# A change to a kernel

A Trainium2 kernel in Tile for eight cores. Each change is traced through the code before it is run; then its result is given, and at the end why.

## The inputs

From the reference program:

~~~python
D_MODEL = 1024
BATCH = 1
SEQ = 512
DEPTH = 2
D_FF = ((8 * D_MODEL // 3 + 127) // 128) * 128
FFN_HALF = 0.5
N_SUB = 3
ML_HEADS = 4
ML_QK = D_MODEL // 2
ML_V = D_MODEL
ML_DK = ML_QK // ML_HEADS
ML_DV = ML_V // ML_HEADS
ML_CHUNK = 64
ML_IN = 2 * ML_QK + 2 * ML_V + 2 * ML_HEADS
MB_EXPAND = 2
MB_DI = MB_EXPAND * D_MODEL
MB_HEADDIM = 64
MB_HEADS = MB_DI // MB_HEADDIM
MB_GROUPS = 4
MB_HPG = MB_HEADS // MB_GROUPS
MB_STATE = 128
MB_CONV = 4
MB_CHUNK = 128
MB_CONV_DIM = MB_DI + 2 * MB_GROUPS * MB_STATE
MB_IN = 2 * MB_DI + 2 * MB_GROUPS * MB_STATE + MB_HEADS
N_MLSTM_LAYERS = (DEPTH + 1) // 2
N_MAMBA_LAYERS = DEPTH // 2
EPS = 1e-6
kernel_name = "hybrid_mlstm_mamba2_macaron_adaln"
_drawn_inputs = setup_float32
def setup_float32(seed: int = 0) -> dict:
    key = jax.random.key(0)
    ks = jax.random.split(key, 24)
    D = D_MODEL
    nrm = lambda k, shape, fan_in: jax.random.normal(k, shape, jnp.float32) * (fan_in ** -0.5)
    u_dt = jax.random.uniform(ks[17], (N_MAMBA_LAYERS, MB_HEADS), jnp.float32)
    dt0 = jnp.exp(u_dt * (math.log(0.1) - math.log(1e-3)) + math.log(1e-3))
    ig_b = 0.5 * jax.random.normal(ks[12], (N_MLSTM_LAYERS, ML_HEADS), jnp.float32)
    fg_b = 3.0 + 3.0 * jax.random.uniform(ks[13], (N_MLSTM_LAYERS, ML_HEADS), jnp.float32)
    return {
        "x": jax.random.normal(ks[0], (BATCH, SEQ, D), jnp.float32),
        "c": jax.random.normal(ks[1], (BATCH, D), jnp.float32),
        "ada_w": 0.5 * nrm(ks[2], (DEPTH, D, 3 * N_SUB * D), D),
        "ada_b": 0.02 * jax.random.normal(ks[3], (DEPTH, 3 * N_SUB * D), jnp.float32),
        "norm_pre": 1.0 + 0.1 * jax.random.normal(ks[4], (DEPTH, N_SUB, D), jnp.float32),
        "norm_post": 1.0 + 0.1 * jax.random.normal(ks[5], (DEPTH, N_SUB, D), jnp.float32),
        "ffn_w1": nrm(ks[6], (DEPTH, 2, D, D_FF), D),
        "ffn_w3": nrm(ks[7], (DEPTH, 2, D, D_FF), D),
        "ffn_w2": nrm(ks[8], (DEPTH, 2, D_FF, D), D_FF),
        "ml_w_in": nrm(ks[9], (N_MLSTM_LAYERS, D, ML_IN), D),
        "ml_b_gate": jnp.concatenate([ig_b, fg_b], axis=-1),
        "ml_norm_w": 1.0 + 0.1 * jax.random.normal(ks[10], (N_MLSTM_LAYERS, ML_V), jnp.float32),
        "ml_w_out": nrm(ks[11], (N_MLSTM_LAYERS, ML_V, D), ML_V),
        "mb_w_in": nrm(ks[14], (N_MAMBA_LAYERS, D, MB_IN), D),
        "mb_conv_w": nrm(ks[15], (N_MAMBA_LAYERS, MB_CONV, MB_CONV_DIM), MB_CONV),
        "mb_conv_b": 0.02 * jax.random.normal(ks[16], (N_MAMBA_LAYERS, MB_CONV_DIM), jnp.float32),
        "mb_dt_bias": dt0 + jnp.log(-jnp.expm1(-dt0)),
        "mb_A_log": jnp.log(jax.random.uniform(ks[18], (N_MAMBA_LAYERS, MB_HEADS), jnp.float32, 1.0, 16.0)),
        "mb_D": 1.0 + 0.1 * jax.random.normal(ks[19], (N_MAMBA_LAYERS, MB_HEADS), jnp.float32),
        "mb_norm_w": 1.0 + 0.1 * jax.random.normal(ks[20], (N_MAMBA_LAYERS, MB_DI), jnp.float32),
        "mb_w_out": nrm(ks[21], (N_MAMBA_LAYERS, MB_DI, D), MB_DI),
    }
def setup_float32(seed=0):
    import zlib
    import numpy as np
    out = dict(_drawn_inputs(seed))
    spreads = {}
    factors = {'mb_conv_b': 8.0, 'mb_D': 2.941}
    for name, (base, spread) in spreads.items():
        noise = np.random.default_rng([zlib.crc32(name.encode()), seed]).standard_normal(out[name].shape)
        drawn = base * np.exp(spread * noise) if base else spread * noise
        out[name] = __import__('jax').numpy.asarray(drawn.astype(out[name].dtype))
    for name, factor in factors.items():
        out[name] = (out[name] * factor).astype(out[name].dtype)
    return out
def setup_inputs():
    return {k: jnp.asarray(v).astype(jnp.bfloat16) for k, v in setup_float32(0).items()}
~~~

## The kernel

This version passes the check below. Parts that the changes do not touch are left out, as marked.

~~~python
from concourse import bass, mybir
import concourse.tile as tile
BF = mybir.dt.bfloat16
F32 = mybir.dt.float32
I32 = mybir.dt.int32
AF = mybir.ActivationFunctionType
OP = mybir.AluOpType
AX = mybir.AxisListType
ALL = [list(range(8))]
EPS = 1e-6
EPS_HI = 1.0223388671875e-3
EPS_LO = 1024 * EPS - EPS_HI
NH = 2
TOK = 512 // NH
OWN = TOK // 8
NT = TOK // 128
KF = (128, 128, 96)
# ... lines 18 to 33 left out
class Net:
    def __init__(self, tc, ins, outs, const, work, psum):
        self.tc, self.nc, self.ins, self.out = tc, tc.nc, ins, outs[0]
        self.const, self.work, self.psum = const, work, psum
        self.pid = self.nc.sync.partition_id()
    def sb(self, shape, dt, name, **kw):
        return self.const.tile(shape, dt, name=name, **kw)
    def wk(self, shape, dt, name, tag=None, **kw):
        return self.work.tile(shape, dt, name=name, tag=tag or name, **kw)
    def ps(self, shape, dt=F32, name="mm", tag=None, **kw):
        return self.psum.tile(shape, dt, name=name, tag=tag or name, **kw)
    def gate(self, dmas, inst):
        if inst is None:
            return
        for d in dmas:
            self.tc.add_manual_dep(
                d.ins,
                inst.ins.name,
                mybir.DependencyInfo(mybir.DependencyClass.Sync, mybir.DependencyReason.DATA),
                reason="paced load",
            )
# ... lines 55 to 61 left out
    def sigmoid(self, x, bias80, tag):
        nc = self.nc
        m, n = x.shape[0], x.shape[-1]
        s = self.wk([128, n], F32, tag)
        v = s[0:m, :]
        nc.scalar.activation(v, x, AF.Relu, bias=bias80[0:m, :])
        nc.scalar.activation(v, v, AF.Exp, scale=-1.0, bias=self.c80[0:m, :])
        nc.scalar.activation(v, v, AF.Ln, bias=1.0)
        nc.scalar.activation(v, v, AF.Exp, scale=-1.0)
        return v
    def consts(self):
        nc = self.nc
        self.ident = self.sb([128, 128], BF, "ident")
# ... lines 75 to 84 left out
        self.c80 = self.sb([128, 1], F32, "c80")
# ... lines 86 to 100 left out
    def load_x(self):
        nc, pid = self.nc, self.pid
# ... lines 103 to 106 left out
        pt = self.ps([128, 8, 64], BF, "xT", tag="mm")
# ... lines 108 to 114 left out
    def rows_to_cols(self, srcs, name):
        nc = self.nc
        n = sum(k for _, k in srcs)
        st = self.sb([n, 128], BF, name + "_r")
# ... lines 119 to 122 left out
        pt = self.ps([128, n], BF, name + "_p", tag="mm")
# ... lines 124 to 127 left out
    def load_small(self):
        ins, nc = self.ins, self.nc
# ... lines 130 to 134 left out
    def load_cols(self):
        ins = self.ins
# ... lines 137 to 142 left out
        t = self.sb([128, 3072], BF, f"ada{l}{s}", tag="ada", bufs=2)
        d = self.nc.sync.dma_start(out=t[:], in_=self.ins["ada_w"][l, :, s * 3072:(s + 1) * 3072])
        return t, [d]
    def mods(self, l, s, adaw):
        nc, tc = self.nc, self.tc
        pm = self.ps([128, 24], F32, "pmod", tag="sm")
        for b in range(24):
            nc.tensor.matmul(pm[:, b:b + 1], lhsT=adaw[:, b * 128:(b + 1) * 128], rhs=self.cact[:],
                             start=True, stop=True)
        mp = self.sb([128, 24], F32, f"mp{l}{s}")
        nc.vector.tensor_copy(mp[:], pm[:])
        mg = self.sb([128, 8, 24], F32, f"mg{l}{s}")
        with tc.collective(replica_groups=ALL, shared_outs=[mg[:]], sems=1, stream="m") as cc:
            inc = cc.remote_dma_broadcast_einops(mg[:], mp[:], remote_sem=cc.sems[0], repeat="R p f -> S p R f")
            cc.wait_inc(cc.sems[0], inc, acquire=[mg[:]])
        m = self.sb([128, 24], F32, f"mod{l}{s}")
        self.mod_in = nc.vector.tensor_reduce(m[:], mg[:].rearrange("p r b -> p b r"), axis=AX.X, op=OP.add)
        nc.vector.tensor_add(m[:], m[:], self.adab[l][:, s * 24:(s + 1) * 24])
        i = l * 3 + s
        gp = self.norms[:, i * 8:(i + 1) * 8]
        gq = self.norms[:, 48 + i * 8:48 + (i + 1) * 8]
        P1 = self.sb([128, 8], F32, f"P1{l}{s}")
        G = self.sb([128, 8], F32, f"G{l}{s}")
        nc.vector.scalar_tensor_tensor(P1[:], m[:, 8:16], 1.0, gp, OP.add, OP.mult)
        nc.vector.scalar_tensor_tensor(G[:], m[:, 16:24], 1.0 if s == 1 else 0.5, gq, OP.mult, OP.mult)
        return P1, m, G
    def meansq(self, p, sq, n):
        self.nc.tensor.matmul(p, lhsT=self.meanw[0:2, :], rhs=self.epsr[:, 0:n], start=True, stop=False)
# ... lines 171 to 177 stand in the diff
        sq = self.wk([128, 8, OWN], BF, f"sqx{h}")
        nc.scalar.activation(sq[:], x[:], AF.Square)
# ... lines 180 to 195 stand in the diff
        with tc.collective(replica_groups=ALL, shared_outs=[rec[:]], sems=1, stream=f"h{h}") as cc:
            inc = cc.remote_dma_broadcast_einops(rec[:], part[:], remote_sem=cc.sems[0],
# ... lines 198 to 204 stand in the diff
        y = self.wk([128, 8, OWN], F32, f"y{h}")
        pt = self.ps([128, W + OWN], F32, "ych", tag="ch")
        py = pt[:, 0:W]
        if not scaled:
            slots = [rec[:, r, :] for r in range(8)]
        else:
            rf = rec[:].rearrange("p (g e) f -> p g e f", e=2)
            s8 = self.wk([128, 4, 2 * OWN], F32, f"s8{h}")
            nc.vector.tensor_tensor(s8[:], rf[:, :, 0, W:W + 2 * OWN], rf[:, :, 1, W:W + 2 * OWN], OP.add)
            s4 = self.wk([128, 4, OWN], F32, f"s4{h}")
            nc.vector.tensor_tensor(s4[:], s8[:, :, 0:OWN], s8[:, :, OWN:2 * OWN], OP.add)
            l4 = self.wk([128, 4, OWN], F32, f"l4{h}")
            nc.scalar.activation(l4[:], s4[:], AF.Ln)
            rb = self.wk([128, 4, OWN], BF, f"rb{h}")
            nc.scalar.activation(rb[:], l4[:], AF.Exp, scale=-0.5)
            t4 = self.wk([128, 4, W], BF, f"t4{h}")
            nc.vector.tensor_tensor(t4[:], rf[:, :, 0, 0:W], rf[:, :, 1, 0:W], OP.add)
# ... lines 222 to 258 stand in the diff
        t3 = self.sb([128, 8, 352], BF, f"w3_{l}{w}", tag="w3", bufs=2)
        t2 = self.sb([128, 3, 1024], BF, f"w2_{l}{w}", tag="w2", bufs=2)
        w2 = ins["ffn_w2"][l, w]
        a = [nc.sync.dma_start(out=t1[:], in_=ins["ffn_w1"][l, w].rearrange("(c p) f -> p c f", p=128))]
# ... lines 263 to 289 stand in the diff
        hd = pid // 2
        q = self.sb([128, 8, 128], BF, "ml_q")
        k = self.sb([128, 8, 128], BF, "ml_k")
        v = self.sb([128, 8, 130], BF, "ml_v")
        o = self.sb([128, 8, 128], BF, "ml_o")
        wo = self.sb([128, 1024], BF, "ml_wo")
        gt = self.sb([128, 8, 8], BF, "ml_gt")
        bg = self.sb([128, 2], BF, "ml_bg")
        nw = self.sb([128, 1], BF, "ml_nw")
        ds = [
            nc.sync.dma_start(out=q[:], in_=w[:, :, bass.ds(hd * 128, 128)]),
            nc.sync.dma_start(out=k[:], in_=w[:, :, bass.ds(hd * 128 + 512, 128)]),
            nc.sync.dma_start(out=v[:, :, 0:128], in_=w[:, :, bass.ds(pid * 128 + 1024, 128)]),
            nc.sync.dma_start(out=v[:, :, 128:129], in_=w[:, :, bass.ds(hd + 3072, 1)]),
            nc.sync.dma_start(out=v[:, :, 129:130], in_=w[:, :, bass.ds(hd + 3076, 1)]),
            nc.sync.dma_start(out=o[:], in_=w[:, :, bass.ds(pid * 128 + 2048, 128)]),
            nc.sync.dma_start(out=wo[:], in_=ins["ml_w_out"][0]),
            nc.sync.dma_start(out=bg[:, 0:1], in_=ins["ml_b_gate"][0:1, bass.ds(hd, 1)].to_broadcast([128, 1])),
# ... lines 308 to 333 stand in the diff
            pv = self.ps([128, 130], F32, "pv", tag="mm")
            for c in range(8):
                nc.tensor.matmul(pv[:], lhsT=ha[:, c, (128 // OWN) * j:(128 // OWN) * (j + 1), :].rearrange("p r f -> p (r f)"), rhs=wv[:, c, :], start=(c == 0),
                                 stop=(c == 7))
            v = self.sb([128, 128], BF, f"v{T0 + j}")
# ... lines 339 to 346 stand in the diff
        nc.scalar.activation(ab[:], gat[:, 1, :], AF.Abs)
        nc.scalar.activation(ab[:], ab[:], AF.Exp, scale=-1.0)
        nc.scalar.activation(ab[:], ab[:], AF.Ln, bias=1.0)
        nc.vector.tensor_scalar(mn[:], gat[:, 1, :], 0.0, None, OP.min)
        nc.vector.tensor_tensor(lf[:], mn[:], ab[:], OP.subtract)
        st["lf"].append(lf)
        pF = self.ps([128, NT], F32, "pF", tag="sm")
        for j in range(NT):
            prev = [st["lf"][t // NT][:, t % NT:t % NT + 1] for t in range(T0 + j)]
            for i, l in enumerate(prev):
                nc.tensor.matmul(pF[:, j:j + 1], lhsT=self.onesf[:], rhs=l, start=(i == 0), stop=False)
            nc.tensor.matmul(pF[:, j:j + 1], lhsT=self.trif[:], rhs=lf[:, j:j + 1], start=(len(prev) == 0), stop=True)
        F = self.wk([128, NT], F32, "Fcol")
        nc.vector.tensor_copy(F[:], pF[:])
# ... lines 361 to 371 stand in the diff
        st["M"].append(M)
        em = self.wk([128, TOK], F32, "em")
        nc.vector.tensor_tensor(em[:], prow[:, 1, :], M[:], OP.add)
        nc.scalar.activation(em[:], em[:], AF.Exp, scale=-1.0)
        nc.vector.tensor_scalar(em[:], em[:], 1e15, None, OP.min)
        st["k"].append(k)
        st["v"] += vs
        pn = self.ps([128, TOK], F32, "pn", tag="acc")
        pd = self.ps([128, TOK], F32, "pden", tag="acc")
        S = T0 + NT
        for i in range(S):
# ... lines 383 to 387 left out
            ui = st["u"][i // NT][:, i % NT:i % NT + 1]
            E = self.wk([128, TOK], F32, "E")
            dg = off + (128 if i >= T0 else 0)
            if dg < TOK:
                nc.scalar.activation(E[:, dg:], M[:, dg:], AF.Exp, scale=-1.0, bias=ui)
            if i >= T0:
                ex = self.wk([128, 128], F32, "ex")
                nc.vector.tensor_scalar(ex[:], M[:, off:off + 128], ui, 0.0, OP.subtract, OP.max)
                nc.scalar.activation(E[:, off:off + 128], ex[:], AF.Exp, scale=-1.0)
                nc.vector.tensor_tensor(E[:, off:off + 128], E[:, off:off + 128], self.trif[:], OP.mult)
            P = self.wk([128, TOK], BF, "P")
# ... lines 399 to 412 stand in the diff
        pss = self.ps([128, TOK], F32, "pss", tag="sm")
        gs = []
        for i, (t, g) in enumerate(zip(hs, gates)):
            if g is None:
                gb = self.wk([128, TOK], BF, f"gat{i}")
                nc.vector.tensor_copy(gb[:], t)
                sq = self.wk([128, TOK], BF, "hsq")
                nc.scalar.activation(sq[:], t, AF.Square)
            else:
                sq = self.wk([128, TOK], BF, "hsq")
                nc.scalar.activation(sq[:], t, AF.Square)
                gb = self.wk([128, TOK], BF, f"gat{i}")
                nc.vector.tensor_tensor(gb[:], t, g, OP.mult)
            nc.tensor.matmul(pss[:], lhsT=self.onesb[:], rhs=sq[:], start=(i == 0), stop=(i == len(hs) - 1))
            gs.append(gb[:])
        hi = part[:, :, 8 * OWN:9 * OWN]
        sv = self.wk([128, TOK], F32, "ssv")
        if bias is None:
            nc.vector.tensor_scalar(sv[:], pss[:], scale, 0.5 * EPS, OP.mult, OP.add)
        else:
            nc.vector.scalar_tensor_tensor(sv[:], pss[:], scale, bias[:], OP.mult, OP.add)
# ... lines 434 to 441 stand in the diff
        grp = pid // 2
        ds = []
        def ld(out, in_):
            ds.append(nc.sync.dma_start(out=out, in_=in_))
        x = self.sb([128, 8, 256], BF, "mb_x")
        z = self.sb([128, 8, 256], BF, "mb_z")
        B = self.sb([128, 8, 128], BF, "mb_B")
        C = self.sb([128, 8, 128], BF, "mb_C")
        dtw = self.sb([128, 8, 4], BF, "mb_dt")
        wo = self.sb([128, 2, 1024], BF, "mb_wo")
        ld(x[:], w[:, :, bass.ds(pid * 256 + 2048, 256)])
        ld(B[:], w[:, :, bass.ds(grp * 128 + 4096, 128)])
        ld(C[:], w[:, :, bass.ds(grp * 128 + 4608, 128)])
        ld(dtw[:], w[:, :, bass.ds(pid * 4 + 5120, 4)])
        ld(z[:], w[:, :, bass.ds(pid * 256, 256)])
        ld(wo[:], ins["mb_w_out"][0].rearrange("(c p) f -> p c f", p=128))
        rows = self.sb([22, 128], BF, "mb_rows")
        for r, (name, lead) in enumerate((("mb_conv_w", 4), ("mb_conv_b", 1))):
            base = 16 * r
            for k in range(lead):
                src = (lambda st, n: ins[name][0, k, bass.ds(st, n)]) if lead == 4 else (
                    lambda st, n: ins[name][0, bass.ds(st, n)])
                ld(rows[base + 4 * k:base + 4 * k + 2, :], src(pid * 256, 256).rearrange("(c p) -> c p", p=128))
                ld(rows[base + 4 * k + 2:base + 4 * k + 3, :], src(grp * 128 + 2048, 128).rearrange("(c p) -> c p", p=128))
                ld(rows[base + 4 * k + 3:base + 4 * k + 4, :], src(grp * 128 + 2560, 128).rearrange("(c p) -> c p", p=128))
        ld(rows[20:22, :], ins["mb_norm_w"][0, :].rearrange("(c p) -> c p", p=128))
# ... lines 468 to 505 stand in the diff
        if h == 0:
            nc.vector.memset(pre[:, :, 0:3], 0.0)
        else:
            nc.vector.tensor_copy(pre[:, :, 0:3], st["pre"][:, :, TOK:TOK + 3])
# ... lines 510 to 516 stand in the diff
                nc.scalar.activation(pre[:, i, 3:], pp[:], AF.Identity)
            pc = self.ps([128, TOK], F32, "pconv", tag="mm")
            for k in range(4):
# ... lines 520 to 531 stand in the diff
        nc.scalar.activation(ab[:], ab[:], AF.Exp, scale=-1.0)
        nc.scalar.activation(ab[:], ab[:], AF.Ln, bias=1.0)
        nc.vector.scalar_tensor_tensor(dt[:], dr[:], 0.0, ab[:], OP.max, OP.add)
        dA = self.wk([128, NT, 4], F32, "dA")
        nc.vector.tensor_tensor(dA[:], dt[:], A[:].unsqueeze(1).to_broadcast([128, NT, 4]), OP.mult)
        pa = self.ps([128, NT + 1, 4], F32, "pa", tag="sm")
# ... lines 538 to 545 left out
        na = self.wk([128, NT, 4], F32, "nacol")
        nc.vector.tensor_scalar(na[:], a[:, 0:NT, :], -1.0, None, OP.mult)
        hi = self.wk([128, NT, 4], BF, "ahi")
# ... lines 549 to 554 stand in the diff
            px = self.ps([128, 3, 128], BF, "px", tag="mm")
            for i in range(3):
                nc.tensor.transpose(px[:, i, :], xc[:, i, j * 128:(j + 1) * 128], self.ident[:])
            nc.vector.tensor_tensor(
                xdt[:, j, :].rearrange("p (h d) -> p h d", h=4), px[:, 0:2, :].rearrange("p c (h d) -> p (c h) d", h=2),
                dt[:, j, :].unsqueeze(2).to_broadcast([128, 4, 64]), OP.mult)
# ... lines 561 to 566 stand in the diff
        pcb = self.ps([128, NB, 128], F32, "pcb", tag="mm")
        b0 = 0
        for i in range(NT):
            n = NT - i
            nc.tensor.matmul(pcb[:, b0:b0 + n, :], lhsT=xc[:, 2, i * 128:(i + 1) * 128], rhs=xc[:, 3, i * 128:TOK],
# ... lines 572 to 577 stand in the diff
            pr = self.ps([128, NB, 128], F32, "prw", tag="mm")
            b = 0
            for i in range(NT):
                for j in range(i, NT):
                    o = pr[:, b, :]
                    nc.tensor.matmul(o, lhsT=hi[:, j, hd:hd + 1].to_broadcast([128, 128]), rhs=self.ident[:], start=True, stop=False)
                    nc.tensor.matmul(o, lhsT=lo[:, j, hd:hd + 1].to_broadcast([128, 128]), rhs=self.ident[:], start=False, stop=(i != j))
                    if i == j:
                        nc.tensor.matmul(o, lhsT=self.ident[:], rhs=self.negm[:], start=False, stop=True)
                    b += 1
            b = 0
            for i in range(NT):
                n = NT - i
                nc.scalar.activation(Wm[:, hd, b:b + n, :], pr[:, b:b + n, :], AF.Exp, bias=na[:, i, hd:hd + 1])
                b += n
            if h:
                pr2 = self.ps([128, TOK], F32, "prw2", tag="mm")
                for j in range(NT):
                    o = pr2[:, j * 128:(j + 1) * 128]
# ... lines 597 to 602 stand in the diff
        ys, gates = [], []
        for c in range(2):
            py = self.ps([128, TOK], F32, "py", tag="acc")
            for e in range(2):
# ... lines 607 to 614 left out
                if h:
                    nc.tensor.matmul(o, lhsT=st["state"][:, hd * 64:(hd + 1) * 64], rhs=cex[:, hd, :], start=False, stop=True)
            y = self.wk([128, TOK], F32, f"ym{c}")
            nc.vector.scalar_tensor_tensor(y[:], xc[:, c, :], Dc[:, c:c + 1], py[:], OP.mult, OP.add)
# ... lines 619 to 624 stand in the diff
            nc.vector.tensor_tensor(ws[:], a[:, NT:NT + 1, :].to_broadcast([128, NT, 4]), a[:, 0:NT, :], OP.subtract)
            nc.scalar.activation(ws[:], ws[:], AF.Exp)
            pst = self.ps([128, 256], F32, "pst", tag="mm")
            for j in range(NT):
                xw = self.wk([128, 4, 64], BF, "xw")
                nc.vector.tensor_tensor(xw[:], xdt[:, j, :].rearrange("p (h d) -> p h d", h=4),
                                        ws[:, j, :].unsqueeze(2).to_broadcast([128, 4, 64]), OP.mult)
                nc.tensor.matmul(pst[:], lhsT=xdt_f[j][:], rhs=xw[:].rearrange("p h d -> p (h d)"), start=(j == 0), stop=(j == NT - 1))
# ... lines 633 to 641 stand in the diff
        with tc.collective(replica_groups=ALL, shared_outs=[xa[:]], sems=1, stream=f"h{h}") as cc:
            inc = cc.remote_dma_broadcast_einops(xa[:], xb[:], remote_sem=cc.sems[0], repeat="R p c f -> S p c R f")
            cc.wait_inc(cc.sems[0], inc, acquire=[xa[:]])
        for j in range(NT):
            o = self.wk([128, 8, 128], BF, "ot")
            pt = self.ps([128, 8, 128], BF, "pot", tag="mm")
            for c in range(8):
                nc.tensor.transpose(pt[:, c, :], xa[:, c, (128 // OWN) * j:(128 // OWN) * (j + 1), :].rearrange("p r f -> p (r f)"), self.ident[:])
            nc.scalar.activation(o[:, 0:4], pt[:, 0:4], AF.Identity)
            nc.vector.tensor_copy(o[:, 4:8], pt[:, 4:8])
            r0 = h * TOK + j * 128
            nc.sync.dma_start(out=self.out[0, r0:r0 + 128, :], in_=o[:].rearrange("p c f -> p (c f)"))
def kernel(tc, ins, outs):
    with tc.tile_pool(name="const", bufs=1) as const, \
            tc.tile_pool(name="work", bufs=1) as work, \
            tc.tile_pool(name="psum", bufs=1, space=bass.MemoryType.PSUM) as psum:
        PS = {"mm": 4, "acc": 2, "sm": 1, "ch": 1}
# ... lines 659 to 664 stand in the diff
        ada, wts, late = {}, {}, {}
        def load(sub, inst):
            ada[sub], a = net.load_ada(*sub)
            if sub[1] == 1:
                wts[sub], b, late[sub] = net.load_ml() if sub[0] == 0 else net.load_mb()
            else:
                wts[sub], b, late[sub] = net.load_ffn(sub[0], sub[1] // 2)
            net.gate(a + b, inst)
        net.load_x()
        load(subs[0], None)
        net.load_cols()
# ... lines 676 to 698 stand in the diff
~~~

## The check

Each version is built for the chip and then run in the instruction-level simulator with its race detector on. The run must end, and the outputs must be finite and agree with the reference within bounds. A version can fail by a data race, a semaphore race, a deadlock, NaN or inf, wrong values, a read of memory that it has not written, or a refusal by the build. The simulator fills memory that was never written with NaN and refuses most reads of bytes that still belong to an earlier tile. Tile gives a tile its slot at its first write; tiles of one tag take their slots in the order in which the code first writes them, while other ready work may be reordered; a deadlock over slots is found when the kernel is built.

## Change 1, to the kernel above

~~~diff
--- before.py
+++ after.py
@@ -171,7 +171,7 @@
         for c in range(8):
             self.nc.tensor.matmul(p, lhsT=self.meanw[:], rhs=sq[:, c, :], start=False, stop=(c == 7))
         return p
-    def pre(self, h, mod, mixer):
+    def pre(self, h, mod, mixer, ha):
         nc, tc = self.nc, self.tc
         P1, m, _ = mod
         x = self.x[h]
@@ -180,16 +180,18 @@
         t = self.wk([128, 8, OWN], F32, f"hx{h}")
         hm = self.wk([128, 8, OWN], BF, f"hm{h}")
         nc.vector.tensor_tensor(t[:], x[:], P1[:].unsqueeze(2).to_broadcast([128, 8, OWN]), OP.mult)
+        yield
         ss = self.ps([128, OWN], F32, "ssx", tag="sm")
         r = self.rsqrt(self.meansq(ss[:], sq, OWN), OWN, f"x{h}")
         nc.vector.tensor_tensor(t[:], t[:], r[:].unsqueeze(1).to_broadcast([128, 8, OWN]), OP.mult)
         nc.vector.tensor_tensor(hm[:], t[:], m[:, 0:8].unsqueeze(2).to_broadcast([128, 8, OWN]), OP.add)
-        ha = self.wk([128, 8, 8, OWN], BF, f"hall{h}")
+        t = self.wk([128, 8, 8, OWN], BF, f"hall{h}")
         pat = "R p c f -> S p c R f" if mixer else "R p c f -> S p R c f"
-        with tc.collective(replica_groups=ALL, shared_outs=[ha[:]], sems=1, stream=f"h{h}") as cc:
-            inc = cc.remote_dma_broadcast_einops(ha[:], hm[:], remote_sem=cc.sems[0], repeat=pat)
-            cc.wait_inc(cc.sems[0], inc, acquire=[ha[:]])
-        return ha
+        with tc.collective(replica_groups=ALL, shared_outs=[t[:]], sems=1, stream=f"h{h}") as cc:
+            inc = cc.remote_dma_broadcast_einops(t[:], hm[:], remote_sem=cc.sems[0], repeat=pat)
+            cc.wait_inc(cc.sems[0], inc, acquire=[t[:]])
+        ha[h] = t
+        yield
     def a2a(self, h, part, width):
         tc = self.tc
         rec = self.wk([128, 8, width], BF, f"rec{h}", tag=f"rec{h}")
@@ -198,7 +200,7 @@
                                                  rearrange="R p S f -> S p R f")
             cc.wait_inc(cc.sems[0], inc, acquire=[rec[:]])
         return rec
-    def post(self, h, rec, mod, scaled):
+    def post(self, h, rec, mod, scaled, hook):
         nc = self.nc
         _, _, G = mod
         W = 8 * OWN
@@ -222,37 +224,46 @@
             t4v = t4[:].rearrange("p g (c f) -> p g c f", c=8)
             nc.vector.tensor_tensor(t4v, t4v, rb[:].unsqueeze(2).to_broadcast([128, 4, 8, OWN]), OP.mult)
             slots = [t4[:, r, :] for r in range(4)]
-        first = None
         for i, v in enumerate(slots):
             m = nc.tensor.matmul(py, lhsT=self.ident[:], rhs=v, start=(i == 0), stop=(i == len(slots) - 1))
-            first = first or m
+            if i == 0 and hook:
+                hook(m)
         sq = self.wk([128, 8, OWN], BF, f"sqy{h}")
         nc.scalar.activation(sq[:], py.rearrange("p (c f) -> p c f", c=8), AF.Square)
         nc.vector.tensor_tensor(y[:], py.rearrange("p (c f) -> p c f", c=8),
                                 G[:].unsqueeze(2).to_broadcast([128, 8, OWN]), OP.mult)
+        yield
         r = self.rsqrt(self.meansq(pt[:, W:W + OWN], sq, OWN), OWN, f"y{h}")
         nc.vector.tensor_tensor(y[:], y[:], r[:].unsqueeze(1).to_broadcast([128, 8, OWN]), OP.mult)
         x = self.x[h]
         nc.vector.tensor_tensor(x[:], x[:], y[:], OP.add)
-        return first
     def down(self, h, srcs, wts, part, W):
         nc = self.nc
-        last = None
         pv = part[:, :, 0:8 * OWN].rearrange("p s (c f) -> p c s f", c=8)
-        per = max(1, 512 // TOK)
-        for d in range(0, 8, per):
-            pd = self.ps([128, per, TOK], F32, "dn", tag="mm")
-            for e in range(per):
-                for k, (s, w) in enumerate(zip(srcs, wts)):
-                    last = nc.tensor.matmul(pd[:, e, :], lhsT=w[:, (d + e) * 128:(d + e + 1) * 128], rhs=s,
-                                            start=(k == 0), stop=(k == len(srcs) - 1))
-            src = pd[:].rearrange("p e (s f) -> p e s f", s=8)
-            for e in range(per):
-                if (d + e) % 4 != 3:
-                    nc.scalar.activation(pv[:, d + e], src[:, e], AF.Identity)
-                else:
-                    nc.vector.tensor_copy(pv[:, d + e], src[:, e])
-        return last
+        pds = [self.ps([128, 2, TOK], F32, "dn", tag="mm") for _ in range(4)]
+        K = len(srcs)
+        def mm(d, e, k):
+            c = 2 * d + e
+            nc.tensor.matmul(pds[d][:, e, :], lhsT=wts[k][:, c * 128:(c + 1) * 128], rhs=srcs[k],
+                             start=(k == 0), stop=(k == K - 1))
+        for d in range(4):
+            for e in range(2):
+                for k in range(K - 1):
+                    mm(d, e, k)
+        if K > 1:
+            yield
+        for d in range(4):
+            for e in range(2):
+                mm(d, e, K - 1)
+            src = pds[d][:].rearrange("p e (s f) -> p e s f", s=8)
+            dst = pv[:, 2 * d:2 * d + 2]
+            if d == 3:
+                nc.scalar.activation(dst[:, 0], src[:, 0], AF.Identity)
+                nc.vector.tensor_copy(dst[:, 1], src[:, 1])
+            elif d == 1:
+                nc.vector.tensor_copy(dst, src)
+            else:
+                nc.scalar.activation(dst, src, AF.Identity)
     def load_ffn(self, l, w):
         nc, ins = self.nc, self.ins
         t1 = self.sb([128, 8, 352], BF, f"w1_{l}{w}", tag="w1", bufs=2)
@@ -263,27 +274,29 @@
         b = [nc.sync.dma_start(out=t3[:], in_=ins["ffn_w3"][l, w].rearrange("(c p) f -> p c f", p=128))]
         b += [nc.sync.dma_start(out=t2[:, 0:2, :], in_=w2[0:256, :].rearrange("(c p) f -> p c f", p=128)),
               nc.sync.dma_start(out=t2[0:96, 2, :], in_=w2[256:352, :])]
-        return (t1, t3, t2), a, b
-    def ffn(self, h, ha, wt):
+        return (lambda: (t1, t3, t2)), a, b
+    def ffn(self, h, ha, wt, out):
         nc = self.nc
         t1, t3, t2 = wt
         gs = []
-        first = None
         for f, m in enumerate(KF):
-            p = self.ps([128, 2, TOK], F32, "up", tag="mm")
+            p = self.ps([128, 2, TOK], F32, "up", tag="mm" if f == 1 else "acc")
             for e, w in enumerate((t1, t3)):
                 for c in range(8):
-                    i = nc.tensor.matmul(p[0:m, e, :], lhsT=w[:, c, f * 128:f * 128 + m], rhs=ha[:, :, c, :],
-                                         start=(c == 0), stop=(c == 7))
-                    first = first or i
-            s = self.sigmoid(p[0:m, 0, :], self.c80, f"sig{f % 2}")
-            g = self.wk([128, TOK], BF, f"g{f}{h}")
-            nc.vector.tensor_tensor(s, s, p[0:m, 0, :], OP.mult)
-            nc.vector.tensor_tensor(g[0:m, :], s, p[0:m, 1, :], OP.mult)
-            gs.append(g[0:m, :])
+                    nc.tensor.matmul(p[0:m, e, :], lhsT=w[:, c, f * 128:f * 128 + m], rhs=ha[:, :, c, :],
+                                     start=(c == 0), stop=(c == 7))
+                if e == 0:
+                    s = self.sigmoid(p[0:m, 0, :], self.c80, f"sig{f % 2}")
+                    nc.vector.tensor_tensor(s, s, p[0:m, 0, :], OP.mult)
+                else:
+                    g = self.wk([128, TOK], BF, f"g{f}{h}")
+                    nc.vector.tensor_tensor(g[0:m, :], s, p[0:m, 1, :], OP.mult)
+                    gs.append(g[0:m, :])
+                yield
         part = self.wk([128, 8, 8 * OWN], BF, f"part{h}", tag=f"part{h}")
-        last = self.down(h, gs, [t2[0:m, k, :] for k, m in enumerate(KF)], part, 8 * OWN)
-        return self.a2a(h, part, 8 * OWN), first, last
+        yield from self.down(h, gs, [t2[0:m, k, :] for k, m in enumerate(KF)], part, 8 * OWN)
+        out[h] = self.a2a(h, part, 8 * OWN)
+        yield
     def load_ml(self):
         nc, ins, pid = self.nc, self.ins, self.pid
         w = ins["ml_w_in"][0].rearrange("(c p) f -> p c f", p=128)
@@ -308,26 +321,30 @@
             nc.sync.dma_start(out=bg[:, 1:2], in_=ins["ml_b_gate"][0:1, bass.ds(hd + 4, 1)].to_broadcast([128, 1])),
             nc.sync.dma_start(out=nw[:], in_=ins["ml_norm_w"][0, :].rearrange("(p o) -> p o", o=1)),
         ]
-        nwf = self.sb([128, 1], F32, "ml_nwf")
-        nc.vector.tensor_copy(nwf[:], nw[:])
         ws = self.sb([128, 1024], BF, "ml_ws")
-        nc.vector.tensor_scalar(ws[:], wo[:], nwf[:], None, OP.mult)
-        return (q, k, v, o, ws, bg), ds[0:2], ds[2:]
+        def prep():
+            nwf = self.sb([128, 1], F32, "ml_nwf")
+            nc.vector.tensor_copy(nwf[:], nw[:])
+            nc.vector.tensor_scalar(ws[:], wo[:], nwf[:], None, OP.mult)
+            return q, k, v, o, ws, bg
+        return prep, ds[0:2], ds[2:]
     def proj(self, ha, w, name, m=128):
         p = self.ps([128, TOK], F32, name, tag="mm")
         for c in range(8):
-            i = self.nc.tensor.matmul(p[0:m, :], lhsT=w[:, c, :], rhs=ha[:, c, :, :], start=(c == 0), stop=(c == 7))
-        return p, i
-    def mlstm(self, h, ha, wt, st):
+            self.nc.tensor.matmul(p[0:m, :], lhsT=w[:, c, :], rhs=ha[:, c, :, :], start=(c == 0), stop=(c == 7))
+        return p
+    def mlstm(self, h, ha, wt, out, st):
         nc = self.nc
         wq, wk_, wv, wo, wout, bg = wt
         T0 = h * NT
-        pq, first = self.proj(ha, wq, "pq")
+        pq = self.proj(ha, wq, "pq")
         q = self.sb([128, TOK], BF, f"q{h}")
         nc.scalar.activation(q[:], pq[:], AF.Identity, scale=128 ** -0.5)
-        pk, _ = self.proj(ha, wk_, "pk")
+        yield
+        pk = self.proj(ha, wk_, "pk")
         k = self.sb([128, TOK], BF, f"k{h}")
         nc.vector.tensor_copy(k[:], pk[:])
+        yield
         gat = self.wk([128, 2, NT], F32, "gat")
         vs = []
         for j in range(NT):
@@ -339,8 +356,10 @@
             nc.scalar.activation(v[:], pv[:, 0:128], AF.Identity)
             nc.vector.tensor_tensor(gat[:, :, j], pv[:, 128:130], bg[:], OP.add)
             vs.append(v)
-        po, _ = self.proj(ha, wo, "po")
+        yield
+        po = self.proj(ha, wo, "po")
         so = self.sigmoid(po[:], self.c80, "so")
+        yield
         lf = self.sb([128, NT], F32, f"lf{h}")
         ab = self.wk([128, NT], F32, "lfa")
         mn = self.wk([128, NT], F32, "lfm")
@@ -361,11 +380,13 @@
         u = self.sb([128, NT], F32, f"u{h}")
         nc.vector.tensor_tensor(u[:], gat[:, 0, :], F[:], OP.subtract)
         st["u"].append(u)
+        yield
         prow = self.ps([128, 2, TOK], F32, "prow", tag="mm")
         for i, col in enumerate((u, F)):
             for j in range(NT):
                 nc.tensor.matmul(prow[:, i, j * 128:(j + 1) * 128], lhsT=col[:, j:j + 1].to_broadcast([128, 128]),
                                  rhs=self.identf[:], start=True, stop=True)
+        yield
         M = self.sb([128, TOK], F32, f"M{h}")
         init = 0.0 if h == 0 else st["M"][h - 1][:, TOK - 1:TOK]
         nc.vector.tensor_tensor_scan(M[:], prow[:, 0, :], self.zero[:], init, OP.max, OP.max)
@@ -399,14 +420,15 @@
             nc.vector.tensor_tensor(P[:, off:], psc[:, off:], E[:, off:], OP.mult)
             nc.tensor.matmul(pn[:, off:], lhsT=st["v"][i][:], rhs=P[:, off:], start=(i == 0), stop=(i == S - 1))
             nc.tensor.matmul(pd[:, off:], lhsT=self.onesb[:], rhs=P[:, off:], start=(i == 0), stop=(i == S - 1))
+            yield
         den = self.wk([128, TOK], F32, "den")
         nc.scalar.activation(den[:], pd[:], AF.Abs)
         nc.vector.tensor_tensor(den[:], den[:], em[:], OP.max)
         nc.vector.scalar_tensor_tensor(den[:], den[:], 0.5 * EPS, den[:], OP.mult, OP.mult)
         hT = self.wk([128, TOK], F32, "hT")
         nc.scalar.activation(hT[:], pn[:], AF.Identity)
-        return self.gated_out(h, [hT[:]], [so], [wout[:]], 1.0 / 256, den), first
-    def gated_out(self, h, hs, gates, wts, scale, bias):
+        yield from self.gated_out(h, [hT[:]], [so], [wout[:]], 1.0 / 256, den, out)
+    def gated_out(self, h, hs, gates, wts, scale, bias, out):
         nc = self.nc
         W = 8 * OWN + 2 * OWN
         part = self.wk([128, 8, W], BF, f"partx{h}", tag=f"partx{h}")
@@ -434,8 +456,9 @@
         ss = sv[:].rearrange("p (s f) -> p s f", s=8)
         nc.vector.tensor_copy(hi, ss)
         nc.vector.tensor_tensor(part[:, :, 9 * OWN:10 * OWN], ss, hi, OP.subtract)
-        last = self.down(h, gs, wts, part, W)
-        return self.a2a(h, part, W), last
+        yield from self.down(h, gs, wts, part, W)
+        out[h] = self.a2a(h, part, W)
+        yield
     def load_mb(self):
         nc, ins, pid = self.nc, self.ins, self.pid
         w = ins["mb_w_in"][0].rearrange("(c p) f -> p c f", p=128)
@@ -468,38 +491,38 @@
         hv = self.sb([128, 3, 4], BF, "mb_hv")
         for i, nme in enumerate(("mb_dt_bias", "mb_A_log", "mb_D")):
             ld(hv[:, i, :], ins[nme][0:1, :].to_broadcast([128, 4]))
-        pt = self.ps([128, 22], BF, "mb_rp", tag="sm")
-        nc.tensor.transpose(pt[:], rows[:], self.ident[0:22, 0:22])
-        cols = self.sb([128, 22], F32, "mb_cols")
-        nc.vector.tensor_copy(cols[:], pt[:])
-        diag = self.sb([128, 16, 128], BF, "mb_diag")
-        for i in range(16):
-            nc.vector.tensor_scalar(diag[:, i, :], self.ident[:], cols[:, i:i + 1], None, OP.mult)
-        ws = self.sb([128, 2, 1024], BF, "mb_ws")
-        for i in range(2):
-            nc.vector.tensor_scalar(ws[:, i, :], wo[:, i, :], cols[:, 20 + i:21 + i], None, OP.mult)
-        b80 = self.sb([128, 4], F32, "mb_b80")
-        nc.vector.tensor_scalar(b80[:], cols[:, 16:20], 80.0, None, OP.add)
-        dtb = self.sb([128, 4], F32, "mb_dtb")
-        nc.vector.tensor_copy(dtb[:], hv[:, 0, :])
-        A = self.sb([128, 4], F32, "mb_A")
-        nc.scalar.activation(A[:], hv[:, 1, :], AF.Exp)
-        nc.vector.tensor_scalar(A[:], A[:], -1.0, None, OP.mult)
-        Dc = self.sb([128, 2], F32, "mb_Dc")
-        for j in range(2):
-            for e in range(2):
-                nc.vector.tensor_copy(Dc[64 * e:64 * e + 64, j:j + 1], hv[64 * e:64 * e + 64, 2, 2 * j + e:2 * j + e + 1])
-        return (x, z, B, C, dtw, ws, cols, diag, dtb, A, Dc, b80), ds[0:1], ds[1:]
-    def mamba(self, h, ha, wt, st):
+        def prep():
+            pt = self.ps([128, 22], BF, "mb_rp", tag="sm")
+            nc.tensor.transpose(pt[:], rows[:], self.ident[0:22, 0:22])
+            cols = self.sb([128, 22], F32, "mb_cols")
+            nc.vector.tensor_copy(cols[:], pt[:])
+            diag = self.sb([128, 16, 128], BF, "mb_diag")
+            for i in range(16):
+                nc.vector.tensor_scalar(diag[:, i, :], self.ident[:], cols[:, i:i + 1], None, OP.mult)
+            ws = self.sb([128, 2, 1024], BF, "mb_ws")
+            for i in range(2):
+                nc.vector.tensor_scalar(ws[:, i, :], wo[:, i, :], cols[:, 20 + i:21 + i], None, OP.mult)
+            b80 = self.sb([128, 4], F32, "mb_b80")
+            nc.vector.tensor_scalar(b80[:], cols[:, 16:20], 80.0, None, OP.add)
+            dtb = self.sb([128, 4], F32, "mb_dtb")
+            nc.vector.tensor_copy(dtb[:], hv[:, 0, :])
+            A = self.sb([128, 4], F32, "mb_A")
+            nc.scalar.activation(A[:], hv[:, 1, :], AF.Exp)
+            nc.vector.tensor_scalar(A[:], A[:], -1.0, None, OP.mult)
+            Dc = self.sb([128, 2], F32, "mb_Dc")
+            for j in range(2):
+                for e in range(2):
+                    nc.vector.tensor_copy(Dc[64 * e:64 * e + 64, j:j + 1], hv[64 * e:64 * e + 64, 2, 2 * j + e:2 * j + e + 1])
+            return x, z, B, C, dtw, ws, cols, diag, dtb, A, Dc, b80
+        return prep, ds[0:1], ds[1:]
+    def mamba(self, h, ha, wt, out, st):
         nc = self.nc
         wx, wz, wB, wC, wdt, wout, cols, diag, dtb, A, Dc, b80 = wt
-        first = None
         pdt = self.ps([128, NT, 4], F32, "pdt", tag="sm")
         for j in range(NT):
             for c in range(8):
-                i = nc.tensor.matmul(pdt[:, j, :], lhsT=ha[:, c, (128 // OWN) * j:(128 // OWN) * (j + 1), :].rearrange("p r f -> p (r f)"), rhs=wdt[:, c, :],
+                nc.tensor.matmul(pdt[:, j, :], lhsT=ha[:, c, (128 // OWN) * j:(128 // OWN) * (j + 1), :].rearrange("p r f -> p (r f)"), rhs=wdt[:, c, :],
                                      start=(c == 0), stop=(c == 7))
-                first = first or i
         dr = self.wk([128, NT, 4], F32, "dr")
         nc.vector.tensor_tensor(dr[:], pdt[:], dtb[:].unsqueeze(1).to_broadcast([128, NT, 4]), OP.add)
         pre = self.sb([128, 4, TOK + 3], BF, f"pre{h}")
@@ -510,7 +533,7 @@
         st["pre"] = pre
         xc = self.sb([128, 4, TOK], BF, f"xc{h}")
         for i, w in enumerate((wx[:, :, 0:128], wx[:, :, 128:256], wB[:], wC[:])):
-            pp, _ = self.proj(ha, w, "pp")
+            pp = self.proj(ha, w, "pp")
             if i % 2:
                 nc.vector.tensor_copy(pre[:, i, 3:], pp[:])
             else:
@@ -520,12 +543,14 @@
                 nc.tensor.matmul(pc[:], lhsT=diag[:, 4 * k + i, :], rhs=pre[:, i, k:k + TOK], start=(k == 0), stop=(k == 3))
             sg = self.sigmoid(pc[:], b80[:, i:i + 1], f"sig{i % 2}")
             nc.vector.scalar_tensor_tensor(xc[:, i, :], pc[:], cols[:, 16 + i:17 + i], sg, OP.add, OP.mult)
+            yield
         sz = []
         for i in range(2):
-            pz, _ = self.proj(ha, wz[:, :, i * 128:(i + 1) * 128], "pz")
+            pz = self.proj(ha, wz[:, :, i * 128:(i + 1) * 128], "pz")
             s = self.wk([128, TOK], BF, f"sz{i}")
             nc.vector.tensor_tensor(s[:], self.sigmoid(pz[:], self.c80, f"sig{i % 2}"), pz[:], OP.mult)
             sz.append(s)
+            yield
         dt = self.wk([128, NT, 4], F32, "dt")
         ab = self.wk([128, NT, 4], F32, "dab")
         nc.scalar.activation(ab[:], dr[:], AF.Abs)
@@ -549,6 +574,7 @@
         lo = self.wk([128, NT, 4], BF, "alo")
         nc.vector.tensor_copy(hi[:], a[:, 0:NT, :])
         nc.vector.tensor_tensor(lo[:], a[:, 0:NT, :], hi[:], OP.subtract)
+        yield
         xdt = self.wk([128, NT, 256], BF, "xdt")
         xdt_f = []
         for j in range(NT):
@@ -561,6 +587,7 @@
             bt = self.wk([128, 128], BF, f"btok{j}")
             nc.scalar.activation(bt[:], px[:, 2, :], AF.Identity)
             xdt_f.append(bt)
+        yield
         blocks = [(i, j) for i in range(NT) for j in range(i, NT)]
         NB = len(blocks)
         cb = self.wk([128, NB, 128], BF, "cb")
@@ -572,6 +599,7 @@
                              start=True, stop=True)
             b0 += n
         nc.vector.tensor_copy(cb[:], pcb[:])
+        yield
         Wm = self.wk([128, 4, NB, 128], BF, "Wm")
         cex = self.wk([128, 4, TOK], BF, "cex") if h else None
         for hd in range(4):
@@ -597,6 +625,7 @@
                     nc.tensor.matmul(o, lhsT=hi[:, j, hd:hd + 1].to_broadcast([128, 128]), rhs=self.ident[:], start=True, stop=False)
                     nc.tensor.matmul(o, lhsT=lo[:, j, hd:hd + 1].to_broadcast([128, 128]), rhs=self.ident[:], start=False, stop=True)
                 nc.scalar.activation(cex[:, hd, :], pr2[:], AF.Exp)
+            yield
         nc.vector.tensor_tensor(Wm[:], Wm[:], cb[:].unsqueeze(1).to_broadcast([128, 4, NB, 128]), OP.mult)
         if h:
             nc.vector.tensor_tensor(cex[:], cex[:], xc[:, 3, :].unsqueeze(1).to_broadcast([128, 4, TOK]), OP.mult)
@@ -619,6 +648,7 @@
             nc.vector.tensor_tensor(y[:], y[:], sz[c][:], OP.mult)
             ys.append(y[:])
             gates.append(None)
+            yield
         if h < NH - 1:
             assert h == 0 and NH == 2
             ws = self.wk([128, NT, 4], F32, "wsd")
@@ -633,9 +663,10 @@
             state = self.sb([128, 256], BF, f"state{h}")
             nc.vector.tensor_copy(state[:], pst[:])
             st["state"] = state
-        return self.gated_out(h, ys, gates, [wout[:, 0, :], wout[:, 1, :]], 1.0 / 512, None), first
+        yield from self.gated_out(h, ys, gates, [wout[:, 0, :], wout[:, 1, :]], 1.0 / 512, None, out)
     def finish(self, h):
         nc, tc = self.nc, self.tc
+        yield
         xb = self.wk([128, 8, OWN], BF, f"hm{h}")
         nc.vector.tensor_copy(xb[:], self.x[h][:])
         xa = self.wk([128, 8, 8, OWN], BF, f"hall{h}")
@@ -659,6 +690,10 @@
         orig = psum.tile
         net = Net(tc, ins, outs, const, work, psum)
         net.ps = lambda shape, dt=F32, name="mm", tag=None: orig(shape, dt, name=name, tag=tag or name, bufs=PS[tag or name])
+        with tc.manual_schedule(engines={mybir.EngineType.PE}):
+            drive(tc, net)
+def drive(tc, net):
+    if True:
         net.consts()
         net.load_small()
         subs = [(l, s) for l in range(2) for s in range(3)]
@@ -676,23 +711,47 @@
         mods = {subs[0]: net.mods(0, 0, ada[0, 0])}
         net.gate(late[0, 0], net.mod_in)
         st = {"lf": [], "u": [], "M": [], "k": [], "v": []}
-        ha = [net.pre(h, mods[0, 0], False) for h in range(NH)]
-        prev = None
+        ha = {}
+        for h in range(NH):
+            for _ in net.pre(h, mods[0, 0], False, ha):
+                pass
+        def chain(h, rec, l, s, nxt, hook):
+            yield from net.post(h, rec, mods[l, s], s == 1, hook)
+            if nxt:
+                yield from net.pre(h, mods[nxt], nxt[1] == 1, ha)
+            else:
+                yield from net.finish(h)
+        PLAN = {"f": (2, 3, 5), "l": (3, 4, 5), "m": (2, 3, 5)}
+        MODS = {"f": 5, "l": 4, "m": 6}
+        pend = None
+        hold = [None]
+        ready = {subs[0]: wts[subs[0]]()}
         for n, (l, s) in enumerate(subs):
             nxt = subs[n + 1] if n + 1 < len(subs) else None
-            cur, ha = ha, []
+            kind = "f" if s != 1 else ("l" if l == 0 else "m")
             for h in range(NH):
-                if s == 1:
-                    (r, _), f = net.mlstm(h, cur[h], wts[l, s], st) if l == 0 else net.mamba(h, cur[h], wts[l, s], st)
+                out = {}
+                if kind == "f":
+                    main = net.ffn(h, ha[h], ready[l, s], out)
+                elif kind == "l":
+                    main = net.mlstm(h, ha[h], ready[l, s], out, st)
                 else:
-                    r, f, _ = net.ffn(h, cur[h], wts[l, s])
-                if h == 0 and nxt:
-                    load(nxt, prev or f)
-                    mods[nxt] = net.mods(*nxt, ada[nxt])
-                prev = net.post(h, r, mods[l, s], s == 1)
-                if h == 0 and nxt:
-                    net.gate(late[nxt], prev)
-                if nxt:
-                    ha.append(net.pre(h, mods[nxt], nxt[1] == 1))
-                else:
-                    net.finish(h)
+                    main = net.mamba(h, ha[h], ready[l, s], out, st)
+                for i, _ in enumerate(main):
+                    if n == 0 and h == 0 and i == 0:
+                        load(nxt, net.mod_in)
+                    if pend and i in PLAN[kind]:
+                        next(pend, None)
+                    if h == 0 and nxt and i == MODS[kind]:
+                        mods[nxt] = net.mods(*nxt, ada[nxt])
+                        ready[nxt] = wts[nxt]()
+                for _ in pend or ():
+                    pass
+                def hook(inst, n=n, h=h, nxt=nxt):
+                    if h == 0 and nxt:
+                        net.gate(late[nxt], inst)
+                    if h == 1 and n + 2 < len(subs):
+                        load(subs[n + 2], inst)
+                pend = chain(h, out[h], l, s, nxt, hook)
+        for _ in pend:
+            pass
~~~

### Trace

1. Hunks in order. `pre` becomes a generator with two yields and stores the gathered tile in `ha[h]`. `post` gains a yield and calls `hook(m)` on its first matmul. `down` takes four `dn` tiles of tag `mm`, runs k < K-1, yields, then runs the last k. `ffn` puts f = 0 and 2 on tag `acc`, f = 1 on `mm`, and yields after each half. `load_ml` and `load_mb` move their preparation into `prep()`. `mlstm`, `mamba`, `gated_out` and `finish` become generators. `kernel` wraps `drive` in `tc.manual_schedule(engines={mybir.EngineType.PE})`. The driver interleaves a pending chain with the main generator through `PLAN` and `MODS`.

2. PSUM sizes. With TOK = 512 // 2 = 256, OWN = 32 and NT = 2, a `dn` tile is 2 x 256 x 4 = 2048 bytes, one bank. `PS = {"mm": 4, "acc": 2, "sm": 1, "ch": 1}` makes eight banks. An `up` tile is 2048 bytes as well. `ych` is (256 + 32) x 4 = 1152 bytes.

3. Does a chain step between yields ask for a slot that the main generator holds? `down` holds all four `mm` slots across its yield. The chain runs `post` (tag `ch`) and `pre` (`ssx`, tag `sm`). `finish` uses `mm`, but for (5,0) it is drained no later than the end of main (5,1). Its steps are at i = 2, 3, 5, while the `down` yield of `ffn` is i = 6, so nothing of the chain runs there. This closes for `mm` in `ffn`.

4. `sm` has one slot. Does any main part keep an `sm` tile live over a yield? `pdt` is read by `dr` before the first yield. `pF` is copied to `F` before the yield. `pss` is read into `sv` before `down`. `pmod` is copied inside `mods`. No printed holder spans a yield. The readers of `pa` lie in left-out lines.

5. `ch`: `pt` lives across the `post` yield. Only `post` uses the tag, and `for _ in pend or (): pass` drains one chain before the next begins. The second group, `pt[:, W:W + OWN]`, starts after py's group has stopped. The Trainium skill's PSUM page says that a starting matmul clears status bits over the bank and leaves data in place, so py survives.

6. Accumulation inside `down`: e = 0 and e = 1 share a bank. For K = 3 the order is e = 0, k = 0, 1; then e = 1, k = 0 (start), 1; after the yield e = 0, k = 2. The start of e = 1 clears the bits of the whole 2 KiB bank on these quadrants, e = 0's included. By the PSUM page's rule, e = 0's k = 2 matmul then finds clear bits and overwrites the partial sum of k = 0, 1. For d = 0, columns 0 to 255 would hold only the k = 2 product, while e = 1 is complete. In the old loop e = 0 finished before e = 1 started. This is a wrong value in chunks 0, 2, 4, 6 of every FFN, finite and silent, and the mamba with K = 2 has it too. That is a first finding, met only if the program runs.

7. Do the values get that far? The PE order is now fixed to the code's order, so the waits of PE instructions need checking. Take `load`: `wts[sub], b, late[sub] = ...`, then `net.gate(a + b, inst)`. For `load_mb`, `return prep, ds[0:1], ds[1:]`, so `late` holds every load after x, the `rows` loads included.

8. When is (1,1), which is n = 4, loaded? The hook with n = 2, h = 1 calls `load(subs[n + 2], inst)`. That chain first steps in main (3, 0) at i = 2, so `ada[nxt]` exists there before i = 5.

9. At n = 3, h = 0, i = 5 = `MODS["f"]` the driver calls `mods[nxt]` and then `ready[nxt] = wts[nxt]()`. That runs `nc.tensor.transpose(pt[:], rows[:], self.ident[0:22, 0:22])`, a PE instruction placed here in PE order. It reads `rows`, so it waits for the late DMAs.

10. Who gates those DMAs? `net.gate(late[nxt], inst)` in `hook`, with n = 3 and h = 0. The chain of (3, 0) is made after main (3, 0) ends, and its first step is in main (3, 1) at i = 2. There `inst` is `post`'s first identity matmul. `gate` adds a Sync dependency of each late load `d.ins` on that matmul ("paced load").

11. Cycle: the transpose waits for `rows`; the `rows` loads wait for `post`'s matmul; that matmul stands after the transpose in PE order. It also comes after the remaining `down` matmuls of (3, 0) and the first `up` halves of (3, 1), all behind the transpose. The TensorE page says that matmuls start and complete in program order, so PE cannot step past it. The old code emitted the transpose early too, but PE was not under a manual schedule and could place it after the gate.

12. Does the mLSTM preparation have the same shape? Its `prep()` at n = 0 holds only VectorE work on `nw` and `wo`, which are late. VectorE is not in the manual set, so that work can be placed later. The FFN preparation is a lambda without instructions. Only the mamba transpose closes a cycle.

13. The first layer's gates close: `net.gate(late[0, 0], net.mod_in)` and `load(nxt, net.mod_in)` name a VectorE reduction already emitted. `mods` of a next sublayer reads `ada`, which belongs to `a` and is gated on an instruction earlier in PE order.

14. FFN reads `ha[:, :, c, :]` on the same gathered layout as before; neither the pattern nor the read changed.

15. Weighing: the cycle of steps 9 to 11 is certain on any schedule that keeps PE in code order, and it stops the build or the run before outputs can be compared. The cleared partial sums of step 6 would give wrong values if the program ended. The forecast is a deadlock through the mamba `rows` transpose, with wrong values second.

Verdict before the run: it deadlocks (chance of passing: 3 in 100).

### Result

The version deadlocked.

~~~text
concourse.bass_interp.DeadlockException: Deadlock detected!
Core 0, ins I-1548, InstDMACopy from kernel.py::468 deadlocked waiting for instruction I-1816, InstMatmult from kernel.py::228 to complete in instruction I-1548
Core 0, ins I-1549, InstDMACopy from kernel.py::468 deadlocked waiting for instruction I-1816, InstMatmult from kernel.py::228 to complete in instruction I-1549
Core 0, ins I-1549, InstDMACopy from kernel.py::468 deadlocked waiting for instruction I-1548, InstDMACopy from kernel.py::468 to start in instruction I-1549
Core 0, ins I-1550, InstDMACopy from kernel.py::468 deadlocked waiting for instruction I-1549, InstDMACopy from kernel.py::468 to start in instruction I-1550
Core 0, ins I-1554, InstDMACopy from kernel.py::468 deadlocked waiting for instruction I-1551, InstDMACopy fro
~~~

## Trying a fix

Steps 9 to 11 hold: I-1548 at line 468 is a DMA issued by `ld` in `load_mb`, and I-1816 at line 228 is the first matmul of `post`; the message is cut after I-1554. The patch also mends step 6's cleared bits in `down`.

~~~diff
--- before.py
+++ after.py
@@ -246,5 +246,5 @@
             c = 2 * d + e
             nc.tensor.matmul(pds[d][:, e, :], lhsT=wts[k][:, c * 128:(c + 1) * 128], rhs=srcs[k],
-                             start=(k == 0), stop=(k == K - 1))
+                             start=(e == 0 and k == 0), stop=(k == K - 1))
         for d in range(4):
             for e in range(2):
@@ -745,7 +745,8 @@
                     if h == 0 and nxt and i == MODS[kind]:
                         mods[nxt] = net.mods(*nxt, ada[nxt])
-                        ready[nxt] = wts[nxt]()
                 for _ in pend or ():
                     pass
+                if h == 1 and nxt:
+                    ready[nxt] = wts[nxt]()
                 def hook(inst, n=n, h=h, nxt=nxt):
                     if h == 0 and nxt:
~~~

`prep()` now follows the drained chain of h = 0, so the gating matmul precedes the `rows` transpose in PE order. In `down`, only e = 0, k = 0 clears the bank; e = 1, k = 0 finds clear bits and overwrites, and later products add. PE order is fixed, so this order holds. The `sm` slot is free between main parts. The remaining risk is another wait or a race that the deadlock hid, which weighs less than the two cured faults. Chance of passing: 80 in 100.

The patched version stopped with an error in the simulator.

~~~text
concourse.bass_interp.WorkerFailure: Worker process crashed during simulation: 1 (exit code 1), 2 (exit code 1), 3 (exit code 1), 4 (exit code 1), 5 (exit code 1), 6 (exit code 1), 7 (exit code 1), 8 (exit code 1)
Worker 1 raised RuntimeError: I-430: start=False matmul into dn_409 outside an open accumulation group in that PSUM bank (none started, already stopped, or the data belongs to another group): missing start=True?
(The other workers' errors are in this exception's `raised`, and on stderr.)
~~~

### A second try, on top of the first

The run shows that the first patch fell short in `down`; whether the deadlock is cured it leaves open, as I-430 comes before I-1548. The message says that I-430, a matmul into the `dn` tile `dn_409`, has start=False outside an open group. That fits e = 1, k = K - 1 under the first try's `stop=(k == K - 1)`: the last matmul of e = 0 has already stopped the group in that bank, so e = 1's last matmul finds none open. Written-bits alone would allow that last matmul to add after the stop, the simulator's group check does not. With a start of its own, e = 1 would clear the bits of an open e = 0, which is the change's own fault. So here each half gets its own start, and e = 0 stops before e = 1 starts. The early part therefore runs e = 0 only; after the yield e = 0 closes, then e = 1 runs whole.

~~~diff
--- before.py
+++ after.py
@@ -246,14 +246,14 @@
             c = 2 * d + e
             nc.tensor.matmul(pds[d][:, e, :], lhsT=wts[k][:, c * 128:(c + 1) * 128], rhs=srcs[k],
-                             start=(e == 0 and k == 0), stop=(k == K - 1))
+                             start=(k == 0), stop=(k == K - 1))
         for d in range(4):
-            for e in range(2):
-                for k in range(K - 1):
-                    mm(d, e, k)
+            for k in range(K - 1):
+                mm(d, 0, k)
         if K > 1:
             yield
         for d in range(4):
-            for e in range(2):
-                mm(d, e, K - 1)
+            mm(d, 0, K - 1)
+            for k in range(K):
+                mm(d, 1, k)
             src = pds[d][:].rearrange("p e (s f) -> p e s f", s=8)
             dst = pv[:, 2 * d:2 * d + 2]
~~~

Each `dn` bank now has one open group at a time, for K = 1, 2 and 3 alike: e = 0 stops before e = 1 starts, and a start leaves the finished data. PE order fixes this. No tile or slot is added. The move of `prep()` stays and has yet to be tested by a run that reaches the `rows` loads; a further wait or race behind it is the main risk left. Chance of passing: 83 in 100.

The patched version passed the check.

The run confirms both repairs together; the patched version was not run on a chip. "whether the deadlock is cured it leaves open" is wrong: the first try's run had already passed the ordering where the build had stopped. Given up are the early e = 1 products in `down` and the early `prep()` for every kind. Calling `prep()` later within the h = 1 main, after its i = 2 step, would likely also do.

## Why change 1 failed

When a load waits, directly or through other instructions, for an instruction of an engine kept in code order, that instruction must stand ahead of every instruction of this engine that needs the load. Here `tc.manual_schedule(engines={mybir.EngineType.PE})` keeps PE in code order, and the `rows` transpose stood ahead of the matmul of `post` on which the `rows` loads are gated. Before the change PE could take the transpose after the gate.

The second fault is one of accumulation groups. By the PSUM page of the Trainium skill, a start clears the written-bits of the whole bank on the quadrants written, so a second start spoils a group still open there. The simulator's group check, where it applies to a matmul, also refuses one without a start that belongs to no open group. The patched version satisfies both: the two halves of a bank run one after the other, each with its own start, as in the old `down`.

On a chip. The build stops while the instructions are being ordered, so no program exists and nothing reaches a chip.

The trace in hindsight. Steps 9 to 11 decided it, and they hold. That PE keeps code order rests on the name `manual_schedule`, a guess the result bears out.

Step 6 names the second fault, and no run tested it as the change wrote it, since the deadlock came first. Its rule of the bits holds for the chip. Its word "silent" likely does not hold for the simulator: the first try's run shows that it checks which group is open in a bank, so it might well have stopped at such a matmul. The first try's single start per bank, with e = 0's stop ahead of e = 1's last matmul, does not get past that check, though the bits alone would allow it. The patched version closes e = 0 before e = 1 starts.

Step 13 says of `ada` that it is "gated on an instruction earlier in PE order". That is too general: the `ada` of (0, 1) is gated on `net.mod_in`, a VectorE reduction, which is also already emitted, so the conclusion stands.

To carry over. When an engine is put under a fixed code order, follow each gated load to the first instruction of that engine that needs it, and check that the gate does not wait for an instruction that stands later in that engine's order. When a loop over accumulating matmuls is split, check that each PSUM bank still has at most one open group at a time on the quadrants written.
